# A change to a kernel

A Trainium2 kernel in raw Bass. Each change is traced through the code before it is run; then its result is given, and at the end why.

## The inputs

From the reference program:

~~~python
D_MODEL = 1024
BATCH = 1
SEQ = 256
DEPTH = 1
GRID_W = 64
CTX_LEN = 256
N_MIXERS = 2
MIXER_NA = 0
MIXER_CONV = 1
N_HEADS = 16
HEAD_DIM = D_MODEL // N_HEADS
WIN_ROWS = 8
WIN_COLS = 16
CONV_WIDTH = 31
N_EXPERTS = 32
TOP_K = 4
D_EXPERT = D_MODEL
SWIGLU_LIMIT = 7.0
SWIGLU_ALPHA = 1.702
EXPERT_BLOCK = 256
NORM_EPS = 1e-6
kernel_name = "hybrid_natten_conformer_moe_diffusion_block"
_drawn_inputs = setup_inputs
def setup_inputs(seed: int = 0) -> dict:
    key = jax.random.key(seed)
    ks = jax.random.split(key, 24)
    d, e, f = D_MODEL, N_EXPERTS, D_EXPERT
    n_na = len(range(MIXER_NA, DEPTH, N_MIXERS))
    n_conv = len(range(MIXER_CONV, DEPTH, N_MIXERS))
    nrm = lambda k, shp, s: jax.random.normal(k, shp, jnp.float32) * s
    return {
        'x': nrm(ks[0], (BATCH, SEQ, d), 1.0),
        'c': nrm(ks[1], (BATCH, d), 1.0),
        'ctx': nrm(ks[2], (BATCH, CTX_LEN, d), 1.0),
        'c_ctx': nrm(ks[3], (d,), 1.0),
        'w_ada': nrm(ks[4], (DEPTH, d, 6 * d), 0.5 * d ** -0.5),
        'b_ada': nrm(ks[5], (DEPTH, 6 * d), 0.01),
        'norm_g': 1.0 + nrm(ks[6], (DEPTH, 4, d), 0.1),
        'w_qkv': nrm(ks[7], (n_na, d, 3 * d), d ** -0.5),
        'w_o': nrm(ks[8], (n_na, d, d), d ** -0.5),
        'rpb': nrm(ks[9], (n_na, N_HEADS, 2 * WIN_ROWS - 1, 2 * WIN_COLS - 1), 0.1),
        'w_pw1': nrm(ks[10], (n_conv, d, 2 * d), d ** -0.5),
        'b_pw1': nrm(ks[11], (n_conv, 2 * d), 0.01),
        'w_dw': nrm(ks[12], (n_conv, CONV_WIDTH, d), CONV_WIDTH ** -0.5),
        'b_dw': nrm(ks[13], (n_conv, d), 0.01),
        'cn_g': 1.0 + nrm(ks[14], (n_conv, d), 0.1),
        'cn_b': nrm(ks[15], (n_conv, d), 0.01),
        'w_pw2': nrm(ks[16], (n_conv, d, d), d ** -0.5),
        'b_pw2': nrm(ks[17], (n_conv, d), 0.01),
        'w_router': nrm(ks[18], (DEPTH, d, e), d ** -0.5),
        'b_router': nrm(ks[19], (DEPTH, e), 0.01),
        'w_gu': nrm(ks[20], (DEPTH, e, d, 2 * f), d ** -0.5),
        'b_gu': nrm(ks[21], (DEPTH, e, 2 * f), 0.01),
        'w_down': nrm(ks[22], (DEPTH, e, f, d), f ** -0.5),
        'b_down': nrm(ks[23], (DEPTH, e, d), 0.01),
    }
def setup_inputs(seed=0):
    import zlib
    import numpy as np
    out = dict(_drawn_inputs(seed))
    spreads = {}
    factors = {'rpb': 3.64, 'b_router': 2.826, 'b_gu': 8.0, 'b_down': 8.0}
    for name, (base, spread) in spreads.items():
        noise = np.random.default_rng([zlib.crc32(name.encode()), seed]).standard_normal(out[name].shape)
        drawn = base * np.exp(spread * noise) if base else spread * noise
        out[name] = __import__('jax').numpy.asarray(drawn.astype(out[name].dtype))
    for name, factor in factors.items():
        out[name] = (out[name] * factor).astype(out[name].dtype)
    return out
~~~

## The kernel

This version passes the check below. Parts that the changes do not touch are left out, as marked.

~~~python
from contextlib import ExitStack
import concourse.bass as bass
from concourse import mybir
F32 = mybir.dt.float32
BF16 = mybir.dt.bfloat16
I32 = mybir.dt.int32
U32 = mybir.dt.uint32
ALU = mybir.AluOpType
ACT = mybir.ActivationFunctionType
AX = mybir.AxisListType
P = 128
D = 1024
KC = D // P
SEQ = 256
CTX = 256
TT = SEQ // P
TA = (SEQ + CTX) // P
KEYS = SEQ + CTX
HEADS = 16
HD = D // HEADS
GRID_W = 64
WIN_ROWS, WIN_COLS = 8, 16
RPB_R, RPB_C = 2 * WIN_ROWS - 1, 2 * WIN_COLS - 1
ROWS = SEQ // GRID_W
BROWS = ROWS + 2
E = 32
TOPK = 4
EPS = 1e-6
LIMIT = 7.0
ALPHA = 1.702
MASKED = -1e30
SLOTS = 64
BANK = 512
GU = 2 * D
UNIT = GU
UNITS = 12
UC = D // P
RING = 4
def build(nc, x, c_cols, ctx, w_ada, b_ada_cols, b_ada, norm_cols, norm_g, w_qkv, w_o, rpb,
          w_router, b_router, w_gu, b_gu, w_down, b_down, out):
    with ExitStack() as stack:
        def sb(name, shape, dt=F32):
            return stack.enter_context(nc.sbuf_tensor(name, shape, dt))
        def sem(name):
            return stack.enter_context(nc.semaphore(name))
        psum = stack.enter_context(nc.psum_tensor("psum", [P, 8, BANK], F32))
# ... lines 47 to 63 left out
        acc = parena[:, 12 * D:14 * D].rearrange("p (t n) -> p t n", t=TT)
        h2T = parena[:, 2 * D:4 * D].rearrange("p (k n) -> p k n", k=KC)
        bd_sb = parena[0:E, 12 * D:13 * D]
        eq, geq = (parena[:, 13 * D + i * 256:13 * D + (i + 1) * 256]
                   .rearrange("p (t k e) -> p t k e", t=TT, k=TOPK) for i in range(2))
        x_sb = sb("x_sb", [P, TT, D])
        h2 = sb("h2", [P, TT, D])
# ... lines 71 to 73 left out
        work = sb("work", [P, 6 * D])
# ... lines 75 to 79 left out
        square = work[:, 5 * D:6 * D]
        scaled = work[:, 3 * D:5 * D].rearrange("p (t n) -> p t n", t=TT)
        probsT = [a.rearrange("p (k n) -> p k n", k=TA) for a in (work[:, 5 * D:6 * D], parena[:, 0:D])]
        xg_sb, gate_sb, up_sb, sig_sb, hid_sb, y_sb = (work[:, i * BANK:(i + 1) * BANK] for i in range(6))
        xgT, hidT = (work[:, i * BANK:(i + 1) * BANK].rearrange("p (c h s) -> p c h s", c=KC // 2, h=2)
                     for i in (6, 7))
        sel = work[:, 8 * BANK:8 * BANK + TT * SLOTS].rearrange("p (t s) -> p t s", t=TT)
        sel_gate = work[:, 9 * BANK:9 * BANK + TT * 2 * SLOTS].rearrange("p (t c s) -> p t c s", t=TT, c=2)
        selT = work[:, 10 * BANK:10 * BANK + SEQ]
        bgu_raw = ring2[0:3 * E, :]
        bgu3 = sb("bgu3", [3 * E, GU], BF16)
        expert_no = sb("expert_no", [3 * E, 1])
        pick = sb("pick", [3 * E, SLOTS], BF16)
        wr_sb = sb("wr_sb", [P, KC, E])
        br_sb = sb("br_sb", [P, E])
        ident = sb("ident", [P, P])
        flip = sb("flip", [P, P])
        before = sb("before", [P, P])
        ones = sb("ones", [P, P])
        slot_no = sb("slot_no", [P, SEQ])
# ... lines 100 to 106 left out
        ss = sb("ss", [P, 12])
# ... lines 108 to 125 left out
        pos = sb("pos", [P, TT, E])
        nblk = sb("nblk", [1, E])
        one_row = sb("one_row", [1, E])
        cum = sb("cum", [1, E + 1])
        first_block = sb("first_block", [1, E + 1], I32)
# ... lines 131 to 138 left out
        squares, vars_ready, std_ready, rstd_ready, xn_ready = (
            sem(n) for n in ("squares", "vars_ready", "std_ready", "rstd_ready", "xn_ready"))
# ... lines 141 to 159 left out
        units_used, sel_ready, selT_ps, selT_sb = (
            sem(n) for n in ("units_used", "sel_ready", "selT_ps", "selT_sb"))
        xg_ps, xg_sb_ready, gu_ps, swiglu, sig_ready = (
            sem(n) for n in ("xg_ps", "xg_sb_ready", "gu_ps", "swiglu", "sig_ready"))
        xgT_ps, xgT_sb, hidT_ps, hidT_sb = (sem(n) for n in ("xgT_ps", "xgT_sb", "hidT_ps", "hidT_sb"))
        y_ps, y_ready, comb_ps, comb_taken = (
            sem(n) for n in ("y_ps", "y_ready", "comb_ps", "comb_taken"))
        fin_step, fin_ready = sem("fin_step"), sem("fin_ready")
        block = stack.enter_context(nc.Block())
        N_CONST = 12
        COUNTED = UNITS - 2
        XG, TURN, GATE, UP, YB, COMB, SELB = 0, 1, 2, 3, 4, 5, 7
        def unit_at(third, u):
            third, n = (third + u // 6) % 3, u % 6
            arena = parena if third == 2 else warena
            base = 0 if third == 2 else third * 6 * UNIT
            return arena[:, base + n * UNIT:base + (n + 1) * UNIT]
        def load_unit(sp, e, third, u):
            ex = bass.ds(e, 1)
            if u < KC:
                src = w_gu[ex, u * P:(u + 1) * P, :].rearrange("o p n -> (o p) n")
                dst = unit_at(third, u)
            else:
                f = 2 * (u - KC)
                src = w_down[ex, f * P:(f + 2) * P, :].rearrange("o (c p) n -> (o p) c n", c=2)
                dst = unit_at(third, u).rearrange("p (c n) -> p c n", c=2)
            sp.dma_start(dst, src).then_inc(unit_in[u], 16)
        def wait_unit_used(sp, u, blocks):
            if u == KC - 1:
                sp.wait_ge(gu_ps, 2 * blocks)
            elif u == UNITS - 1:
                sp.wait_ge(y_ps, blocks)
            else:
                sp.wait_ge(units_used, COUNTED * blocks + (u + 1 if u < KC else u))
        @block.sync
        def _(sp):
# ... lines 196 to 203 left out
            for b in range(6):
                if b >= 2:
                    sp.wait_ge(ada_used, 2 * (b - 1))
                sp.dma_start(qkv_blk[b], wq[:, :, b * BANK:(b + 1) * BANK]).then_inc(qkv_in[b], 16)
            sp.wait_ge(proj_ps, 8)
            for i in range(4):
# ... lines 210 to 216 left out
            sp.dma_start(wr_sb[:], w_router[0].rearrange("(k p) e -> p k e", p=P)).then_inc(tables_in, 16)
            sp.dma_start(br_sb[:], b_router.to_broadcast([P, E])).then_inc(tables_in, 16)
            sp.wait_ge(proj_ps, 16)
            sp.dma_start(wo_sb, w_o[0].rearrange("(k p) n -> p k n", p=P)).then_inc(wo_in, 16)
# ... lines 221 to 224 left out
            for part in range(3):
                sp.dma_start(bgu_raw[part * E:(part + 1) * E, :], b_gu).then_inc(bgu_in, 16)
            sp.wait_ge(scores_ps, HEADS)
            for u in range(KC, UNITS):
# ... lines 229 to 236 left out
                sp.wait_ge(unit_in[u], 16)
                load_unit(sp, 1, 2, u)
            def load_expert(e, third, units):
                before_last = sp.value_load(first_block[0:1, bass.ds(e - 1, 1)], min_val=0, max_val=4 * E)
                last = sp.value_load(first_block[0:1, bass.ds(e, 1)], min_val=1, max_val=4 * E)
                for u in units:
                    if u < 6:
                        wait_unit_used(sp, u + 6, before_last)
                    else:
                        wait_unit_used(sp, u - 6, last)
                    sp.wait_ge(unit_in[u], landed)
                    load_unit(sp, e, third, u)
                sp.reg_add(landed, landed, 16)
# ... lines 250 to 256 left out
            for t in range(TT):
                sp.wait_ge(fin_ready, t + 1)
                sp.dma_start(out[0, t * P:(t + 1) * P, :], h2[:, t, :]).then_inc(out_done, 16)
            sp.wait_ge(out_done, 16 * TT)
        @block.gpsimd
        def _(pool):
            made = 0
            def make(ins):
                nonlocal made
                made += 1
                ins.then_inc(const_ready, 1)
                pool.wait_ge(const_ready, made)
# ... lines 269 to 285 left out
            for i in range(4 * KC):
# ... lines 287 to 290 left out
                if i >= RING:
                    last = i - RING
                    pool.wait_ge(ada_step, (KC + 1) * (last // KC) + last % KC + 1)
                pool.dma_start(ring[i % RING], w_ada[0, k * P:(k + 1) * P, (2 + cb) * D:(3 + cb) * D]) \
                    .then_inc(ring_in[i % RING], 16)
# ... lines 296 to 315 left out
            def part_of(ins):
                nonlocal split
                split += 1
                ins.then_inc(bgu_step, 1)
                pool.wait_ge(bgu_step, split)
# ... lines 321 to 328 left out
        def _(pe):
            pe.wait_ge(const_ready, N_CONST)
            pe.wait_ge(silu_ready, 2)
            def turn_tokens(k):
                if k == 0:
                    pe.wait_ge(xn_ready, TA)
                if k >= 4:
                    pe.wait_ge(xT_dve if k % 2 == 0 else xT_act, k // 2 - 1)
                for t in range(TA):
                    mm = pe.transpose(psum[:, k % 4, t * P:(t + 1) * P], xn[:, t, k * P:(k + 1) * P], ident[:])
                mm.then_inc(xT_ps, 1)
# ... lines 340 to 353 left out
            def ada_sum(cb):
                pe.wait_ge(ada_step, (KC + 1) * (cb + 1))
                if cb >= 1:
                    pe.wait_ge(rows_ready, cb)
                for h in range(2):
                    mm = pe.matmul(psum[:, 6 + h, :], ones[:], ada_acc[:, h * BANK:(h + 1) * BANK],
                                   start=True, stop=True)
                mm.then_inc(ada_sum_ps, 1)
# ... lines 362 to 402 left out
            def turn_probs(h):
                pe.wait_ge(norm_ready, h + 1)
                if h >= 1:
                    pe.wait_ge(probsT_sb, h)
                for k in range(TA):
                    for t in range(TT):
                        o = (k % 2) * SEQ + t * P
                        mm = pe.transpose(psum[:, 4 + k // 2, o:o + P], probs[h % 2][:, t, k * P:(k + 1) * P], ident[:])
                mm.then_inc(probsT_ps, 1)
            def values(j):
                pe.wait_ge(probsT_sb, 2 * j + 2)
                if j < 2:
                    pe.wait_ge(rows_ready, 4)
                else:
                    pe.wait_ge(oT_ready, j - 1)
                for k in range(TA):
                    for o in range(2):
                        h = 2 * j + o
                        mm = pe.matmul(psum[o * HD:(o + 1) * HD, 6 + j % 2, 0:SEQ], v_sb[:, k, h * HD:(h + 1) * HD],
                                       probsT[o][:, k, :], start=(k == 0), stop=(k == TA - 1))
                mm.then_inc(pv_ps, 1)
# ... lines 424 to 439 left out
            for k in range(KC):
                if k >= 4:
                    pe.wait_ge(h2T_dve if k % 2 == 0 else h2T_act, k // 2 - 1)
                for t in range(TT):
                    mm = pe.transpose(psum[:, k % 4, t * P:(t + 1) * P], h2[:, t, k * P:(k + 1) * P], ident[:])
# ... lines 445 to 457 left out
            pe.matmul(psum[:, 5, 2 * E:3 * E], ones[:], member[:, 0, :], start=True, stop=False)
            pe.matmul(psum[:, 5, 2 * E:3 * E], ones[:], member[:, 1, :], start=False, stop=True).then_inc(pos_ps, 1)
            pe.wait_ge(gates_ready, TT)
            for t in range(TT):
# ... lines 462 to 467 left out
                    mm = pe.matmul(psum[:, 2 * t + h, :], gatesT[:, t * P:(t + 1) * P],
                                   bd_sb[:, h * BANK:(h + 1) * BANK], start=True, stop=True)
            mm.then_inc(bdown_ps, 1)
            def combine(g, n):
                t, h = n // 2, n % 2
                if n == 0:
                    pe.wait_ge(y_ready, g + 1)
                    pe.wait_ge(selT_sb, g + 1)
                pe.wait_ge(comb_taken, 4 * g + n + 3)
                half = slice(h * SLOTS, (h + 1) * SLOTS)
                pe.matmul(psum[:, COMB + h, :], selT[half, t * P:(t + 1) * P], y_sb[half, :],
                          start=True, stop=True).then_inc(comb_ps, 1)
            pe.wait_ge(blocks_ready, 1)
            pe.wait_ge(bgu_step, 6)
            pe.wait_ge(comb_taken, 4)
            def expert(e, third):
                unit = [unit_at(third, u) for u in range(UNITS)]
                g_first = pe.value_load(first_block[0:1, bass.ds(e, 1)], min_val=0, max_val=4 * E)
                g_end = pe.value_load(first_block[0:1, bass.ds(e + 1, 1)], min_val=1, max_val=4 * E)
                with pe.Fori(g_first, g_end) as g:
                    pe.wait_ge(sel_ready, g + 1)
                    pe.wait_ge(selT_sb, g + 1)
                    for t in range(TT):
                        mm = pe.transpose(psum[:, SELB, t * P:(t + 1) * P],
                                          sel_gate[:, t].rearrange("p c s -> p (c s)"), ident[:])
                    mm.then_inc(selT_ps, 1)
                    for t in range(TT):
                        for h in range(2):
                            mm = pe.matmul(psum[h * SLOTS:(h + 1) * SLOTS, XG, :], sel[:, t, :],
                                           h2[:, t, h * BANK:(h + 1) * BANK], start=(t == 0), stop=(t == TT - 1))
                    mm.then_inc(xg_ps, 1)
                    combine(g, 0)
                    pe.wait_ge(xg_sb_ready, g + 1)
                    for c in range(KC // 2):
                        mm = pe.transpose(psum[:, TURN, c * P:(c + 1) * P], xg_sb[:, c * P:(c + 1) * P], ident[:])
                    mm.then_inc(xgT_ps, 1)
                    combine(g, 1)
                    for b in range(2):
                        for h in range(2):
                            c0 = b * D + h * BANK
                            pe.matmul(psum[h * SLOTS:(h + 1) * SLOTS, GATE + b, :], pick[:], bgu3[:, c0:c0 + BANK],
                                      start=True, stop=False)
                    pe.wait_ge(xgT_sb, g + 1)
                    for k in range(KC):
                        pe.wait_ge(unit_in[k], 16 * e + 16)
                        for b in range(2):
                            for h in range(2):
                                c0 = b * D + h * BANK
                                mm = pe.matmul(psum[h * SLOTS:(h + 1) * SLOTS, GATE + b, :], xgT[:, k % 4, k // 4, :],
                                               unit[k][:, c0:c0 + BANK], start=False, stop=(k == KC - 1))
                            if k == KC - 1:
                                mm.then_inc(gu_ps, 1)
                        if k < KC - 1:
                            mm.then_inc(units_used, 1)
                    combine(g, 2)
                    combine(g, 3)
                    pe.wait_ge(swiglu, 4 * g + 4)
                    for c in range(KC // 2):
                        mm = pe.transpose(psum[:, TURN, c * P:(c + 1) * P], hid_sb[:, c * P:(c + 1) * P], ident[:])
                    mm.then_inc(hidT_ps, 1)
                    pe.wait_ge(hidT_sb, g + 1)
                    for f in range(KC):
                        if f % 2 == 0:
                            pe.wait_ge(unit_in[KC + f // 2], 16 * e + 16)
                        for h in range(2):
                            mm = pe.matmul(psum[h * SLOTS:(h + 1) * SLOTS, YB, :], hidT[:, f % 4, f // 4, :],
                                           unit[KC + f // 2][:, (f % 2) * D + h * BANK:(f % 2) * D + (h + 1) * BANK],
                                           start=(f == 0), stop=(f == KC - 1))
                        if f == KC - 1:
                            mm.then_inc(y_ps, 1)
                        elif f % 2 == 1:
                            mm.then_inc(units_used, 1)
            with pe.Fori(0, E // 3) as i:
                for r in range(3):
                    expert(pe.snap(3 * i + r), 2 * r % 3)
            for e in range(E - E % 3, E):
                expert(e, 2 * e % 3)
            total = pe.value_load(first_block[0:1, E:E + 1], min_val=1, max_val=4 * E)
            for n in range(4):
                combine(total, n)
        @block.scalar
        def _(act):
            act.wait_ge(consts_in, 48)
            act.activation(csig[:], c_sb[:], ACT.Sigmoid).then_inc(csig_ready, 1)
            for t in range(TA):
# ... lines 553 to 557 left out
                if t > 0:
                    act.wait_ge(squares, t)
                act.activation(square, src, ACT.Square, accum_out=ss[:, t:t + 1]).then_inc(squares, 1)
            def deviation(n, lo, hi):
                act.wait_ge(vars_ready, n)
                act.activation(std[:, lo:hi], var[:, lo:hi], ACT.Sqrt).then_inc(std_ready, 1)
            deviation(1, 0, TA)
            for k in range(1, KC, 2):
                act.wait_ge(xT_ps, k + 1)
                act.copy(hT[:, k, :], psum[:, k % 4, :]).then_inc(xT_act, 1)
            act.wait_ge(xT_act, KC // 2)
            act.wait_ge(a1_ready, 2)
# ... lines 570 to 574 left out
            for n in range(24):
# ... lines 576 to 583 left out
                ins.then_inc(proj_sb, 1)
            def take_heads(j):
                act.wait_ge(pv_ps, j + 1)
                act.copy(oT[:, j, :], psum[:, 6 + j % 2, 0:SEQ]).then_inc(oT_ready, 1)
            for h in range(HEADS):
                act.wait_ge(negmax_ready, h + 1)
# ... lines 590 to 593 left out
                for t in range(TT):
                    act.activation(probs[h % 2][:, t, :], psum[:, 2 * (h % 2) + t, :], ACT.Exp,
                                   bias=negmax[:, h, t:t + 1],
                                   accum_out=psumexp[:, h, t:t + 1]).then_inc(probs_ready, 1)
                if h >= 3 and h % 2 == 1:
                    take_heads((h - 3) // 2)
            take_heads(KC - 1)
            for t in range(TT):
                act.wait_ge(attn_out_ps, t + 1)
                act.wait_ge(squares, TA + t)
                act.activation(square, psum[:, 4 + 2 * t:6 + 2 * t, :].rearrange("p b n -> p (b n)"), ACT.Square,
                               accum_out=ss[:, 4 + t:5 + t]).then_inc(squares, 1)
            deviation(2, 4, 6)
            for t in range(TT):
                act.wait_ge(x1_ready, t + 1)
                act.wait_ge(squares, TA + 2 + t)
                act.activation(square, x_sb[:, t, :], ACT.Square, accum_out=ss[:, 6 + t:7 + t]).then_inc(squares, 1)
            deviation(3, 6, 8)
            for k in range(1, KC, 2):
                act.wait_ge(h2T_ps, k + 1)
                act.copy(h2T[:, k, :], psum[:, k % 4, 0:SEQ]).then_inc(h2T_act, 1)
            act.wait_ge(route, 1)
            for t in range(TT):
                act.activation(e4[:, t, :], top8[:, t, 0:TOPK], ACT.Exp, bias=ntop[:, t:t + 1],
                               accum_out=e4s[:, t:t + 1]).then_inc(top_exp, 1)
            act.wait_ge(blocks_ready, 1)
            act.wait_ge(bdown_ps, 1)
            for t in range(TT):
                for h in range(2):
                    act.copy(acc[:, t, h * BANK:(h + 1) * BANK], psum[:, 2 * t + h, :]).then_inc(comb_taken, 1)
            turned = psum[:, TURN, :].rearrange("p (c h s) -> p c h s", c=KC // 2, h=2)
            with act.Fori(0, E) as e:
                g_first = act.value_load(first_block[0:1, bass.ds(e, 1)], min_val=0, max_val=4 * E)
                g_end = act.value_load(first_block[0:1, bass.ds(e + 1, 1)], min_val=1, max_val=4 * E)
                with act.Fori(g_first, g_end) as g:
                    act.wait_ge(xg_ps, g + 1)
                    act.copy(xg_sb, psum[:, XG, :]).then_inc(xg_sb_ready, 1)
                    act.wait_ge(xgT_ps, g + 1)
                    act.copy(xgT, turned).then_inc(xgT_sb, 1)
                    act.wait_ge(swiglu, 4 * g + 1)
                    act.activation(sig_sb, gate_sb, ACT.Sigmoid, scale=ALPHA).then_inc(sig_ready, 1)
                    act.wait_ge(hidT_ps, g + 1)
                    act.copy(hidT, turned).then_inc(hidT_sb, 1)
                    act.wait_ge(y_ps, g + 1)
                    act.copy(y_sb, psum[:, YB, :]).then_inc(y_ready, 1)
            for t in range(TT):
                act.wait_ge(fin_step, t + 1)
                act.wait_ge(squares, TA + 4 + t)
                act.activation(square, acc[:, t, :], ACT.Square, accum_out=ss[:, 8 + t:9 + t]).then_inc(squares, 1)
            deviation(4, 8, 10)
        @block.vector
        def _(dve):
            def inverse_deviation(n, n_squares, lo, hi):
                dve.wait_ge(squares, n_squares)
                dve.tensor_scalar(var[:, lo:hi], ss[:, lo:hi], 1.0 / D, EPS, ALU.mult, ALU.add).then_inc(vars_ready, 1)
                dve.wait_ge(std_ready, n)
                dve.reciprocal(rstd[:, lo:hi], std[:, lo:hi]).then_inc(rstd_ready, 1)
                dve.wait_ge(rstd_ready, n)
# ... lines 652 to 656 left out
            for t in range(TA):
                src = x_sb[:, t, :] if t < TT else ctx_sb[:, t - TT, :]
                dve.tensor_scalar(xn[:, t, :], src, rstd[:, t:t + 1], None, ALU.mult).then_inc(xn_ready, 1)
            def take_tokens(k):
                dve.wait_ge(xT_ps, k + 1)
                dve.tensor_copy(hT[:, k, :], psum[:, k % 4, :]).then_inc(xT_dve, 1)
# ... lines 663 to 669 left out
            dve.tensor_tensor(ada[:].rearrange("p (b c) v -> p b c v", b=4), adaT,
                              bac[:].rearrange("p (b c) -> p b c", b=4).unsqueeze(3).to_broadcast([P, 4, 4, 2]),
                              ALU.add).then_inc(a1_ready, 1)
            dve.wait_ge(a1_ready, 1)
            dve.scalar_tensor_tensor(out=a1[:], in0=ada[:, KC:2 * KC, :], scalar=1.0,
                                     in1=ng0[:].unsqueeze(2).to_broadcast([P, KC, 2]),
                                     op0=ALU.add, op1=ALU.mult).then_inc(a1_ready, 1)
            dve.wait_ge(a1_ready, 2)
            dve.wait_ge(xT_dve, KC // 2)
            for v in range(2):
                for k in range(0, KC, 2):
                    half = hT[:, k, v * SEQ:(v + 1) * SEQ]
                    dve.tensor_scalar(half, half, a1[:, k, v:v + 1], ada[:, k, v:v + 1],
                                      ALU.mult, ALU.add).then_inc(hT_dve, 1)
            step = 0
            for cb in range(4):
# ... lines 686 to 740 left out
            for t in range(TT):
# ... lines 742 to 744 left out
                dve.wait_ge(res_step, t + 1)
                dve.tensor_tensor(x_sb[:, t, :], scaled[:, t, :], x_sb[:, t, :], ALU.add).then_inc(x1_ready, 1)
            inverse_deviation(3, TA + 4, 6, 8)
            dve.wait_ge(bgu_step, 6)
            for t in range(TT):
# ... lines 750 to 752 left out
                dve.wait_ge(res_step, TT + t + 1)
                dve.tensor_tensor(h2[:, t, :], scaled[:, t, :], sh2_row, ALU.add).then_inc(h2_ready, 1)
            for k in range(0, KC, 2):
                dve.wait_ge(h2T_ps, k + 1)
                dve.tensor_copy(h2T[:, k, :], psum[:, k % 4, 0:SEQ]).then_inc(h2T_dve, 1)
            steps = [1]
            def routed(ins):
                steps[0] += 1
                ins.then_inc(route_step, 1)
                dve.wait_ge(route_step, steps[0] - 1)
# ... lines 763 to 766 left out
            for t in range(TT):
                routed(dve.max(top8[:, t, :], logits[:, t, :]))
                routed(dve.max_index(idx8[:, t, :], top8[:, t, :], logits[:, t, :]))
            dve.tensor_scalar(ntop[:], top8[:, :, 0], -1.0, None, ALU.mult).then_inc(route, 1)
            routed(dve.tensor_copy(idxf[:], idx8[:]))
            for t in range(TT):
                routed(dve.tensor_tensor(eq[:, t], slot_no[:, 0:E].unsqueeze(1).to_broadcast([P, TOPK, E]),
                                         idxf[:, t, 0:TOPK].unsqueeze(2).to_broadcast([P, TOPK, E]), ALU.is_equal))
                dve.tensor_reduce(member[:, t, :], eq[:, t].rearrange("p k e -> p e k"), AX.X,
                                  ALU.add).then_inc(member_ready, 1)
            dve.wait_ge(top_exp, TT)
            routed(dve.reciprocal(e4r[:], e4s[:]))
            routed(dve.tensor_tensor(g4[:], e4[:], e4r[:].unsqueeze(2).to_broadcast([P, TT, TOPK]), ALU.mult))
            for t in range(TT):
                routed(dve.tensor_tensor(geq[:, t], eq[:, t], g4[:, t, :].unsqueeze(2).to_broadcast([P, TOPK, E]),
                                         ALU.mult))
                dve.tensor_reduce(gates[:, t, :], geq[:, t].rearrange("p k e -> p e k"), AX.X,
                                  ALU.add).then_inc(gates_ready, 1)
            dve.wait_ge(pos_ps, 1)
            dve.wait_ge(member_ready, TT)
            routed(dve.scalar_tensor_tensor(out=pos[:], in0=psum[:, 5, 0:TT * E].rearrange("p (t e) -> p t e", t=TT),
                                            scalar=1.0, in1=member, op0=ALU.add, op1=ALU.mult))
            routed(dve.tensor_scalar(pos[:], pos[:], -1.0, None, ALU.add))
            counts = psum[0:1, 5, 2 * E:3 * E]
            routed(dve.tensor_scalar(nblk[:], counts, float(SLOTS), 1.0, ALU.is_gt, ALU.add))
            for more in range(2, SEQ // SLOTS):
                routed(dve.scalar_tensor_tensor(out=nblk[:], in0=counts, scalar=float(more * SLOTS), in1=nblk[:],
                                                op0=ALU.is_gt, op1=ALU.add))
            routed(dve.memset(one_row[:], 1.0))
            routed(dve.memset(cum[:, 0:1], 0.0))
            routed(dve.tensor_tensor_scan(cum[:, 1:E + 1], one_row[:], nblk[:], 0.0, ALU.mult, ALU.add))
            routed(dve.tensor_copy(first_block[:], cum[:]))
            dve.wait_ge(gatesT_ps, 1)
            dve.tensor_copy(gatesT, psum[0:E, 6, 0:SEQ]).then_inc(gatesT_sb, 1)
            dve.memset(y_sb, 0.0).then_inc(y_ready, 1)
            dve.memset(selT, 0.0).then_inc(selT_sb, 1)
            dve.memset(one_row[:], 1.0).then_inc(units_used, COUNTED)
            dve.wait_ge(selT_sb, 1)
            dve.wait_ge(y_ready, 1)
            dve.wait_ge(route_step, steps[0] - 1)
            dve.memset(cum[:, 0:1], 0.0).then_inc(blocks_ready, 1)
            def add_rows(g, part):
                for n in part:
                    t, h = n // 2, n % 2
                    a = acc[:, t, h * BANK:(h + 1) * BANK]
                    dve.wait_ge(comb_ps, 4 * g + n + 1)
                    dve.wait_ge(comb_taken, 4 * g + n + 1)
                    dve.tensor_tensor(a, psum[:, COMB + h, :], a, ALU.add).then_inc(comb_taken, 1)
            with dve.Fori(0, E) as e:
                g_first = dve.value_load(first_block[0:1, bass.ds(e, 1)], min_val=0, max_val=4 * E)
                g_end = dve.value_load(first_block[0:1, bass.ds(e + 1, 1)], min_val=1, max_val=4 * E)
                with dve.Fori(g_first, g_end) as g:
                    j0 = nc.s_assert_within((g - g_first) * SLOTS, 0, SEQ - SLOTS,
                                            skip_runtime_bounds_check_because="an expert has at most SEQ / SLOTS blocks")
                    for t in range(TT):
                        dve.tensor_scalar(sel[:, t, :], slot_no[:, bass.ds(j0, SLOTS)], pos[:, t, bass.ds(e, 1)],
                                          None, ALU.is_equal)
                        dve.tensor_scalar(sel_gate[:, t], slot_no[:, bass.ds(j0, SLOTS)].unsqueeze(1)
                                          .to_broadcast([P, 2, SLOTS]), pos[:, t, bass.ds(e, 1)],
                                          gates[:, t, bass.ds(e, 1)], ALU.is_equal, ALU.mult)
                    dve.tensor_scalar(pick[:], expert_no[:].to_broadcast([3 * E, SLOTS]),
                                      slot_no[0:3 * E, bass.ds(e, 1)], None, ALU.is_equal).then_inc(sel_ready, 1)
                    add_rows(g, (0, 1))
                    dve.wait_ge(gu_ps, 2 * g + 1)
                    dve.tensor_scalar(gate_sb, psum[:, GATE, :], LIMIT, None, ALU.min).then_inc(swiglu, 1)
                    dve.wait_ge(gu_ps, 2 * g + 2)
                    dve.tensor_scalar(up_sb, psum[:, UP, :], LIMIT, -LIMIT, ALU.min, ALU.max).then_inc(swiglu, 1)
                    dve.wait_ge(sig_ready, g + 1)
                    dve.tensor_tensor(sig_sb, gate_sb, sig_sb, ALU.mult).then_inc(swiglu, 1)
                    dve.wait_ge(swiglu, 4 * g + 3)
                    dve.scalar_tensor_tensor(out=hid_sb, in0=up_sb, scalar=1.0, in1=sig_sb,
                                             op0=ALU.add, op1=ALU.mult).then_inc(swiglu, 1)
                    add_rows(g, (2, 3))
                    dve.wait_ge(selT_ps, g + 1)
                    dve.tensor_copy(selT, psum[:, SELB, 0:SEQ]).then_inc(selT_sb, 1)
            total = dve.value_load(first_block[0:1, E:E + 1], min_val=1, max_val=4 * E)
            add_rows(total, range(4))
            for t in range(TT):
                dve.wait_ge(comb_taken, 4 * total + 8)
                dve.memset(ntop[:, t:t + 1], 0.0).then_inc(fin_step, 1)
            inverse_deviation(4, TA + 6, 8, 10)
            for t in range(TT):
                dve.scalar_tensor_tensor(out=acc[:, t, :], in0=acc[:, t, :], scalar=rstd[:, 8 + t:9 + t],
                                         in1=g2_row[:], op0=ALU.mult, op1=ALU.mult).then_inc(fin_step, 1)
                dve.wait_ge(fin_step, TT + t + 1)
                dve.tensor_tensor(h2[:, t, :], acc[:, t, :], x_sb[:, t, :], ALU.add).then_inc(fin_ready, 1)
def kernel(**inputs):
    import numpy as np
    import concourse.bacc as bacc
    from concourse.bass_utils import run_bass_kernel_spmd as run
    a = {n: np.asarray(v) for n, v in inputs.items()}
    def cols(v):
        return np.ascontiguousarray(np.moveaxis(v.reshape(v.shape[:-1] + (-1, P)), -1, 0))
    host = {
# ... lines 861 to 880 left out
    for name, v in host.items():
        arrays[f"in_{name}"] = np.ascontiguousarray(v)
        args.append(nc.dram_tensor(f"in_{name}", v.shape, F32, kind="ExternalInput").ap())
    out = nc.dram_tensor("out_0", (1, SEQ, D), F32, kind="ExternalOutput").ap()
# ... lines 885 to 888 left out
~~~

## The check

Each version is built for the chip and then run in the instruction-level simulator with its race detector on. The run must end, and the outputs must be finite and agree with the reference within bounds. A version can fail by a data race, a semaphore race, a deadlock, NaN or inf, wrong values, a read of memory that it has not written, or a refusal by the build. The simulator fills memory that was never written with NaN and refuses most reads of bytes that still belong to an earlier tile.

## Change 1, to the kernel above

~~~diff
--- before.py
+++ after.py
@@ -29,7 +29,11 @@
 LIMIT = 7.0
 ALPHA = 1.702
 MASKED = -1e30
-SLOTS = 64
+SLOTS = 32
+PARTS = P // SLOTS
+PW = D // PARTS
+PC = PW // P
+BLOCKS = E + TOPK * SEQ // SLOTS
 BANK = 512
 GU = 2 * D
 UNIT = GU
@@ -80,11 +84,11 @@
         square = work[:, 5 * D:6 * D]
         scaled = work[:, 3 * D:5 * D].rearrange("p (t n) -> p t n", t=TT)
         probsT = [a.rearrange("p (k n) -> p k n", k=TA) for a in (work[:, 5 * D:6 * D], parena[:, 0:D])]
-        xg_sb, gate_sb, up_sb, sig_sb, hid_sb, y_sb = (work[:, i * BANK:(i + 1) * BANK] for i in range(6))
-        xgT, hidT = (work[:, i * BANK:(i + 1) * BANK].rearrange("p (c h s) -> p c h s", c=KC // 2, h=2)
+        xg_sb, gate_sb, up_sb, sig_sb, hid_sb, y_sb = (work[:, i * BANK:i * BANK + PW] for i in range(6))
+        xgT, hidT = (work[:, i * BANK:i * BANK + PW].rearrange("p (c q s) -> p c q s", c=PC, q=PARTS)
                      for i in (6, 7))
         sel = work[:, 8 * BANK:8 * BANK + TT * SLOTS].rearrange("p (t s) -> p t s", t=TT)
-        sel_gate = work[:, 9 * BANK:9 * BANK + TT * 2 * SLOTS].rearrange("p (t c s) -> p t c s", t=TT, c=2)
+        sel_gate = work[:, 9 * BANK:9 * BANK + TT * P].rearrange("p (t q s) -> p t q s", t=TT, q=PARTS)
         selT = work[:, 10 * BANK:10 * BANK + SEQ]
         bgu_raw = ring2[0:3 * E, :]
         bgu3 = sb("bgu3", [3 * E, GU], BF16)
@@ -166,9 +170,12 @@
             sem(n) for n in ("y_ps", "y_ready", "comb_ps", "comb_taken"))
         fin_step, fin_ready = sem("fin_step"), sem("fin_ready")
         block = stack.enter_context(nc.Block())
+        last_comb = (4, 0)
         N_CONST = 12
         COUNTED = UNITS - 2
-        XG, TURN, GATE, UP, YB, COMB, SELB = 0, 1, 2, 3, 4, 5, 7
+        XG_SEL, TURN, GATE_UP, YB, COMB = 0, 1, 2, 3, 4
+        xg_at, selT_at = psum[:, XG_SEL, 0:PW], psum[:, XG_SEL, PW:PW + SEQ]
+        turn_at, y_at = psum[:, TURN, 0:PW], psum[:, YB, 0:PW]
         def unit_at(third, u):
             third, n = (third + u // 6) % 3, u % 6
             arena = parena if third == 2 else warena
@@ -186,7 +193,7 @@
             sp.dma_start(dst, src).then_inc(unit_in[u], 16)
         def wait_unit_used(sp, u, blocks):
             if u == KC - 1:
-                sp.wait_ge(gu_ps, 2 * blocks)
+                sp.wait_ge(gu_ps, blocks)
             elif u == UNITS - 1:
                 sp.wait_ge(y_ps, blocks)
             else:
@@ -237,8 +244,8 @@
                 sp.wait_ge(unit_in[u], 16)
                 load_unit(sp, 1, 2, u)
             def load_expert(e, third, units):
-                before_last = sp.value_load(first_block[0:1, bass.ds(e - 1, 1)], min_val=0, max_val=4 * E)
-                last = sp.value_load(first_block[0:1, bass.ds(e, 1)], min_val=1, max_val=4 * E)
+                before_last = sp.value_load(first_block[0:1, bass.ds(e - 1, 1)], min_val=0, max_val=BLOCKS)
+                last = sp.value_load(first_block[0:1, bass.ds(e, 1)], min_val=1, max_val=BLOCKS)
                 for u in units:
                     if u < 6:
                         wait_unit_used(sp, u + 6, before_last)
@@ -468,71 +475,67 @@
                     mm = pe.matmul(psum[:, 2 * t + h, :], gatesT[:, t * P:(t + 1) * P],
                                    bd_sb[:, h * BANK:(h + 1) * BANK], start=True, stop=True)
             mm.then_inc(bdown_ps, 1)
-            def combine(g, n):
-                t, h = n // 2, n % 2
-                if n == 0:
+            def part_rows(q):
+                return slice(q * SLOTS, (q + 1) * SLOTS)
+            def combine(g, t, bank=COMB):
+                if t == 0:
                     pe.wait_ge(y_ready, g + 1)
                     pe.wait_ge(selT_sb, g + 1)
-                pe.wait_ge(comb_taken, 4 * g + n + 3)
-                half = slice(h * SLOTS, (h + 1) * SLOTS)
-                pe.matmul(psum[:, COMB + h, :], selT[half, t * P:(t + 1) * P], y_sb[half, :],
-                          start=True, stop=True).then_inc(comb_ps, 1)
+                if bank == COMB:
+                    pe.wait_ge(comb_taken, 2 * g + t + 2)
+                for q in range(PARTS):
+                    mm = pe.matmul(psum[:, bank + q, 0:PW], selT[part_rows(q), t * P:(t + 1) * P],
+                                   y_sb[part_rows(q), :], start=True, stop=True)
+                mm.then_inc(comb_ps, 1)
             pe.wait_ge(blocks_ready, 1)
             pe.wait_ge(bgu_step, 6)
-            pe.wait_ge(comb_taken, 4)
+            pe.wait_ge(comb_taken, TT)
+            gate_up = psum[:, GATE_UP, :].rearrange("p (b n) -> p b n", b=2)
+            def gate_and_up(rows, q):
+                return rows.rearrange("p (b n) -> p b n", b=2)[:, :, q * PW:(q + 1) * PW]
             def expert(e, third):
                 unit = [unit_at(third, u) for u in range(UNITS)]
-                g_first = pe.value_load(first_block[0:1, bass.ds(e, 1)], min_val=0, max_val=4 * E)
-                g_end = pe.value_load(first_block[0:1, bass.ds(e + 1, 1)], min_val=1, max_val=4 * E)
+                g_first = pe.value_load(first_block[0:1, bass.ds(e, 1)], min_val=0, max_val=BLOCKS)
+                g_end = pe.value_load(first_block[0:1, bass.ds(e + 1, 1)], min_val=1, max_val=BLOCKS)
                 with pe.Fori(g_first, g_end) as g:
                     pe.wait_ge(sel_ready, g + 1)
                     pe.wait_ge(selT_sb, g + 1)
                     for t in range(TT):
-                        mm = pe.transpose(psum[:, SELB, t * P:(t + 1) * P],
-                                          sel_gate[:, t].rearrange("p c s -> p (c s)"), ident[:])
+                        mm = pe.transpose(selT_at[:, t * P:(t + 1) * P],
+                                          sel_gate[:, t].rearrange("p q s -> p (q s)"), ident[:])
                     mm.then_inc(selT_ps, 1)
                     for t in range(TT):
-                        for h in range(2):
-                            mm = pe.matmul(psum[h * SLOTS:(h + 1) * SLOTS, XG, :], sel[:, t, :],
-                                           h2[:, t, h * BANK:(h + 1) * BANK], start=(t == 0), stop=(t == TT - 1))
+                        for q in range(PARTS):
+                            mm = pe.matmul(xg_at[part_rows(q), :], sel[:, t, :],
+                                           h2[:, t, q * PW:(q + 1) * PW], start=(t == 0), stop=(t == TT - 1))
                     mm.then_inc(xg_ps, 1)
                     combine(g, 0)
                     pe.wait_ge(xg_sb_ready, g + 1)
-                    for c in range(KC // 2):
-                        mm = pe.transpose(psum[:, TURN, c * P:(c + 1) * P], xg_sb[:, c * P:(c + 1) * P], ident[:])
+                    for c in range(PC):
+                        mm = pe.transpose(turn_at[:, c * P:(c + 1) * P], xg_sb[:, c * P:(c + 1) * P], ident[:])
                     mm.then_inc(xgT_ps, 1)
-                    combine(g, 1)
-                    for b in range(2):
-                        for h in range(2):
-                            c0 = b * D + h * BANK
-                            pe.matmul(psum[h * SLOTS:(h + 1) * SLOTS, GATE + b, :], pick[:], bgu3[:, c0:c0 + BANK],
-                                      start=True, stop=False)
+                    for q in range(PARTS):
+                        pe.matmul(gate_up[part_rows(q)], pick[:], gate_and_up(bgu3[:], q), start=True, stop=False)
                     pe.wait_ge(xgT_sb, g + 1)
                     for k in range(KC):
                         pe.wait_ge(unit_in[k], 16 * e + 16)
-                        for b in range(2):
-                            for h in range(2):
-                                c0 = b * D + h * BANK
-                                mm = pe.matmul(psum[h * SLOTS:(h + 1) * SLOTS, GATE + b, :], xgT[:, k % 4, k // 4, :],
-                                               unit[k][:, c0:c0 + BANK], start=False, stop=(k == KC - 1))
-                            if k == KC - 1:
-                                mm.then_inc(gu_ps, 1)
-                        if k < KC - 1:
-                            mm.then_inc(units_used, 1)
-                    combine(g, 2)
-                    combine(g, 3)
+                        for q in range(PARTS):
+                            mm = pe.matmul(gate_up[part_rows(q)], xgT[:, k % PC, k // PC, :],
+                                           gate_and_up(unit[k], q), start=False, stop=(k == KC - 1))
+                        mm.then_inc(units_used if k < KC - 1 else gu_ps, 1)
+                    combine(g, 1)
                     pe.wait_ge(swiglu, 4 * g + 4)
-                    for c in range(KC // 2):
-                        mm = pe.transpose(psum[:, TURN, c * P:(c + 1) * P], hid_sb[:, c * P:(c + 1) * P], ident[:])
+                    for c in range(PC):
+                        mm = pe.transpose(turn_at[:, c * P:(c + 1) * P], hid_sb[:, c * P:(c + 1) * P], ident[:])
                     mm.then_inc(hidT_ps, 1)
                     pe.wait_ge(hidT_sb, g + 1)
                     for f in range(KC):
                         if f % 2 == 0:
                             pe.wait_ge(unit_in[KC + f // 2], 16 * e + 16)
-                        for h in range(2):
-                            mm = pe.matmul(psum[h * SLOTS:(h + 1) * SLOTS, YB, :], hidT[:, f % 4, f // 4, :],
-                                           unit[KC + f // 2][:, (f % 2) * D + h * BANK:(f % 2) * D + (h + 1) * BANK],
-                                           start=(f == 0), stop=(f == KC - 1))
+                        for q in range(PARTS):
+                            c0 = (f % 2) * D + q * PW
+                            mm = pe.matmul(y_at[part_rows(q), :], hidT[:, f % PC, f // PC, :],
+                                           unit[KC + f // 2][:, c0:c0 + PW], start=(f == 0), stop=(f == KC - 1))
                         if f == KC - 1:
                             mm.then_inc(y_ps, 1)
                         elif f % 2 == 1:
@@ -542,9 +545,9 @@
                     expert(pe.snap(3 * i + r), 2 * r % 3)
             for e in range(E - E % 3, E):
                 expert(e, 2 * e % 3)
-            total = pe.value_load(first_block[0:1, E:E + 1], min_val=1, max_val=4 * E)
-            for n in range(4):
-                combine(total, n)
+            total = pe.value_load(first_block[0:1, E:E + 1], min_val=1, max_val=BLOCKS)
+            for t in range(TT):
+                combine(total, t, last_comb[t])
         @block.scalar
         def _(act):
             act.wait_ge(consts_in, 48)
@@ -619,15 +622,15 @@
             act.wait_ge(blocks_ready, 1)
             act.wait_ge(bdown_ps, 1)
             for t in range(TT):
-                for h in range(2):
-                    act.copy(acc[:, t, h * BANK:(h + 1) * BANK], psum[:, 2 * t + h, :]).then_inc(comb_taken, 1)
-            turned = psum[:, TURN, :].rearrange("p (c h s) -> p c h s", c=KC // 2, h=2)
+                act.copy(acc[:, t, :], psum[:, 2 * t:2 * t + 2, :].rearrange("p b n -> p (b n)")) \
+                    .then_inc(comb_taken, 1)
+            turned = turn_at.rearrange("p (c q s) -> p c q s", c=PC, q=PARTS)
             with act.Fori(0, E) as e:
-                g_first = act.value_load(first_block[0:1, bass.ds(e, 1)], min_val=0, max_val=4 * E)
-                g_end = act.value_load(first_block[0:1, bass.ds(e + 1, 1)], min_val=1, max_val=4 * E)
+                g_first = act.value_load(first_block[0:1, bass.ds(e, 1)], min_val=0, max_val=BLOCKS)
+                g_end = act.value_load(first_block[0:1, bass.ds(e + 1, 1)], min_val=1, max_val=BLOCKS)
                 with act.Fori(g_first, g_end) as g:
                     act.wait_ge(xg_ps, g + 1)
-                    act.copy(xg_sb, psum[:, XG, :]).then_inc(xg_sb_ready, 1)
+                    act.copy(xg_sb, xg_at).then_inc(xg_sb_ready, 1)
                     act.wait_ge(xgT_ps, g + 1)
                     act.copy(xgT, turned).then_inc(xgT_sb, 1)
                     act.wait_ge(swiglu, 4 * g + 1)
@@ -635,7 +638,7 @@
                     act.wait_ge(hidT_ps, g + 1)
                     act.copy(hidT, turned).then_inc(hidT_sb, 1)
                     act.wait_ge(y_ps, g + 1)
-                    act.copy(y_sb, psum[:, YB, :]).then_inc(y_ready, 1)
+                    act.copy(y_sb, y_at).then_inc(y_ready, 1)
             for t in range(TT):
                 act.wait_ge(fin_step, t + 1)
                 act.wait_ge(squares, TA + 4 + t)
@@ -788,10 +791,12 @@
                                             scalar=1.0, in1=member, op0=ALU.add, op1=ALU.mult))
             routed(dve.tensor_scalar(pos[:], pos[:], -1.0, None, ALU.add))
             counts = psum[0:1, 5, 2 * E:3 * E]
-            routed(dve.tensor_scalar(nblk[:], counts, float(SLOTS), 1.0, ALU.is_gt, ALU.add))
-            for more in range(2, SEQ // SLOTS):
-                routed(dve.scalar_tensor_tensor(out=nblk[:], in0=counts, scalar=float(more * SLOTS), in1=nblk[:],
-                                                op0=ALU.is_gt, op1=ALU.add))
+            begun = geq[0:1].rearrange("p t k e -> p (t k e)").rearrange("p (e n) -> p e n", e=E)
+            routed(dve.tensor_tensor(begun, counts.unsqueeze(2).to_broadcast([1, E, SEQ // SLOTS]),
+                                     slot_no[0:1, 0:SEQ:SLOTS].unsqueeze(1).to_broadcast([1, E, SEQ // SLOTS]),
+                                     ALU.is_gt))
+            routed(dve.tensor_reduce(nblk[:], begun, AX.X, ALU.add))
+            routed(dve.tensor_scalar(nblk[:], nblk[:], 1.0, None, ALU.max))
             routed(dve.memset(one_row[:], 1.0))
             routed(dve.memset(cum[:, 0:1], 0.0))
             routed(dve.tensor_tensor_scan(cum[:, 1:E + 1], one_row[:], nblk[:], 0.0, ALU.mult, ALU.add))
@@ -805,16 +810,15 @@
             dve.wait_ge(y_ready, 1)
             dve.wait_ge(route_step, steps[0] - 1)
             dve.memset(cum[:, 0:1], 0.0).then_inc(blocks_ready, 1)
-            def add_rows(g, part):
-                for n in part:
-                    t, h = n // 2, n % 2
-                    a = acc[:, t, h * BANK:(h + 1) * BANK]
-                    dve.wait_ge(comb_ps, 4 * g + n + 1)
-                    dve.wait_ge(comb_taken, 4 * g + n + 1)
-                    dve.tensor_tensor(a, psum[:, COMB + h, :], a, ALU.add).then_inc(comb_taken, 1)
+            def add_rows(g, t, bank=COMB):
+                a = acc[:, t, :].rearrange("p (q n) -> p q n", q=PARTS)
+                dve.wait_ge(comb_ps, 2 * g + t + 1)
+                dve.wait_ge(comb_taken, 2 * g + t + 1)
+                dve.tensor_tensor(a, psum[:, bank:bank + PARTS, 0:PW], a, ALU.add) \
+                    .then_inc(comb_taken, 1)
             with dve.Fori(0, E) as e:
-                g_first = dve.value_load(first_block[0:1, bass.ds(e, 1)], min_val=0, max_val=4 * E)
-                g_end = dve.value_load(first_block[0:1, bass.ds(e + 1, 1)], min_val=1, max_val=4 * E)
+                g_first = dve.value_load(first_block[0:1, bass.ds(e, 1)], min_val=0, max_val=BLOCKS)
+                g_end = dve.value_load(first_block[0:1, bass.ds(e + 1, 1)], min_val=1, max_val=BLOCKS)
                 with dve.Fori(g_first, g_end) as g:
                     j0 = nc.s_assert_within((g - g_first) * SLOTS, 0, SEQ - SLOTS,
                                             skip_runtime_bounds_check_because="an expert has at most SEQ / SLOTS blocks")
@@ -822,27 +826,26 @@
                         dve.tensor_scalar(sel[:, t, :], slot_no[:, bass.ds(j0, SLOTS)], pos[:, t, bass.ds(e, 1)],
                                           None, ALU.is_equal)
                         dve.tensor_scalar(sel_gate[:, t], slot_no[:, bass.ds(j0, SLOTS)].unsqueeze(1)
-                                          .to_broadcast([P, 2, SLOTS]), pos[:, t, bass.ds(e, 1)],
+                                          .to_broadcast([P, PARTS, SLOTS]), pos[:, t, bass.ds(e, 1)],
                                           gates[:, t, bass.ds(e, 1)], ALU.is_equal, ALU.mult)
                     dve.tensor_scalar(pick[:], expert_no[:].to_broadcast([3 * E, SLOTS]),
                                       slot_no[0:3 * E, bass.ds(e, 1)], None, ALU.is_equal).then_inc(sel_ready, 1)
-                    add_rows(g, (0, 1))
-                    dve.wait_ge(gu_ps, 2 * g + 1)
-                    dve.tensor_scalar(gate_sb, psum[:, GATE, :], LIMIT, None, ALU.min).then_inc(swiglu, 1)
-                    dve.wait_ge(gu_ps, 2 * g + 2)
-                    dve.tensor_scalar(up_sb, psum[:, UP, :], LIMIT, -LIMIT, ALU.min, ALU.max).then_inc(swiglu, 1)
+                    add_rows(g, 0)
+                    dve.wait_ge(gu_ps, g + 1)
+                    dve.tensor_scalar(gate_sb, psum[:, GATE_UP, 0:PW], LIMIT, None, ALU.min).then_inc(swiglu, 1)
+                    dve.tensor_scalar(up_sb, psum[:, GATE_UP, PW:2 * PW], LIMIT, -LIMIT, ALU.min, ALU.max).then_inc(swiglu, 1)
                     dve.wait_ge(sig_ready, g + 1)
                     dve.tensor_tensor(sig_sb, gate_sb, sig_sb, ALU.mult).then_inc(swiglu, 1)
                     dve.wait_ge(swiglu, 4 * g + 3)
                     dve.scalar_tensor_tensor(out=hid_sb, in0=up_sb, scalar=1.0, in1=sig_sb,
                                              op0=ALU.add, op1=ALU.mult).then_inc(swiglu, 1)
-                    add_rows(g, (2, 3))
+                    add_rows(g, 1)
                     dve.wait_ge(selT_ps, g + 1)
-                    dve.tensor_copy(selT, psum[:, SELB, 0:SEQ]).then_inc(selT_sb, 1)
-            total = dve.value_load(first_block[0:1, E:E + 1], min_val=1, max_val=4 * E)
-            add_rows(total, range(4))
-            for t in range(TT):
-                dve.wait_ge(comb_taken, 4 * total + 8)
+                    dve.tensor_copy(selT, selT_at).then_inc(selT_sb, 1)
+            total = dve.value_load(first_block[0:1, E:E + 1], min_val=1, max_val=BLOCKS)
+            for t in range(TT):
+                add_rows(total, t, last_comb[t])
+                dve.wait_ge(comb_taken, 2 * total + 3 + t)
                 dve.memset(ntop[:, t:t + 1], 0.0).then_inc(fin_step, 1)
             inverse_deviation(4, TA + 6, 8, 10)
             for t in range(TT):
~~~

### Trace

**1. Hunks, in order.**
- Constants: `SLOTS` 64→32; new `PARTS`=4, `PW`=256, `PC`=2, `BLOCKS`=32+4·256/32=64.
- Views of `work`: six [128,256] buffers, `xgT`/`hidT` as [128,2,4,32], `sel_gate` as [128,2,4,32].
- PSUM map: bank 0 holds xg (0:256) and selT (256:512); 1 TURN; 2 gate and up; 3 y; 4–7 COMB. `last_comb = (4, 0)`.
- `wait_unit_used`: `gu_ps` counts one per block.
- `value_load` limits become `BLOCKS`.
- PE: `combine(g, t, bank)`, four row tiles and four banks; transposes, xg, gate/up and down matmuls in four quadrants.
- ACT: two `acc` copies instead of four; narrower copies.
- DVE block count: `begun` over `geq`, reduce, max.
- DVE `add_rows(g, t, bank)`, SwiGLU reads, `selT` copy.
- DVE tail: each `fin_step` follows its own `add_rows`, with wait `2 * total + 3 + t` instead of one wait for all four adds.

**2. Block count.** Is 64 enough? The counts sum to 1024 over 32 experts; the sum of max(1, ceil(n/32)) is at most 32+32=64. `begun` has TT·TOPK·E=256 elements, viewed as 32×8. Thresholds `slot_no[0:1, 0:SEQ:SLOTS]` are 0, 32, …, 224, so the reduce gives ceil(n/32): n=33 gives 2, n=256 gives 8, and n=0 is raised to 1. `counts` is the only PSUM tensor input.

`begun` overwrites `geq`, which the gates reduces read earlier on the same VectorE queue. That queue is strict FIFO, and the Trainium skill's VectorE page has the next op start after the pipe empties; what orders those reads before the write here is `routed`'s wait on the `pos` steps that stand between them. `routed` waits on each step, covering the read-after-write from `begun` to `nblk`. `acc` overlays `geq`, but ACT first waits for `blocks_ready`, which follows the last `route_step` wait. This closes.

**3. Layout.** xg row 32q+s, column n is model column 256q+n. Transposing chunk c puts model column 256q+128c+p at `xgT[p, c, q, s]`. For k=5 the code reads `xgT[:, 1, 2, :]`, which is 512+128=640=5·128. k=0 gives (0,0), k=7 gives (1,3): 768+128=896. The down product uses the same mapping for f and `c0 = (f % 2) * D + q * PW`. Gate and up: `gate_and_up` yields [.,2,256], 512 columns, one bank; VectorE reads `0:PW` and `PW:2 * PW`. Correct.

**4. Accumulation bits.** Does one start erase another group? `start=True` clears a bank for the quadrants written. xg part q owns quadrant q of bank 0, t=0 starts and t=1 adds; the selT transposes in that bank finish earlier and only their bits, not data, are cleared. Bank 2 has one group per quadrant, started by the `pick` matmul and ended at k=7. Bank 3 likewise. `combine` uses row tiles at partitions 0, 32, 64, 96, which the TensorE page allows, each into its own bank `bank + q`, so row tiles never share a bank. No fault.

**5. Shared bank 0.** Can ACT's read of `xg_at` meet VectorE's read of `selT_at`? ACT's copy increments `xg_sb_ready`; PE then transposes, ACT copies `xgT`, PE computes gate/up and raises `gu_ps`; VectorE waits `gu_ps >= g + 1` well before copying `selT_at`. They are ordered. Block g+1 writes bank 0 after `selT_sb >= g + 2`: the memset gives 1, and block g's copy gives g+2. Closed. Bank 2's readers finish before `swiglu` reaches 4g+4, which PE awaits.

**6. Combine counts.** ACT supplies `comb_taken`=2. Let n=2g+t.
- n=0: PE waits 2, satisfied by ACT; VectorE waits `comb_ps` 1 and adds, giving 3.
- n=1: PE waits 3, met only by that add.
- n=20 (g=10): PE waits 22 = 2+20, all earlier adds.

`add_rows` waits for `comb_taken >= n + 1`; after add n−2 the value is 2+(n−1)=n+1, so the earlier add to the same `acc[:, t]` has ended. PE reaches gate/up before `combine(g, 1)`, and VectorE performs add (g,0) before waiting for `gu_ps`: no cycle. `units_used` gets 7+3=10 = `COUNTED`; `gu_ps` gets 1. `selT` is rewritten only after `add_rows(g, 1)`, hence after `combine(g, 1)` completed. `y_sb` is rewritten after `y_ps`, which follows both combines on PE, whose matmuls complete in order.

First trip: `combine(0, ·)` reads the zeros memset into `selT` and all 256 columns of `y_sb`.

**7. Last combines and banks 0–3.** `combine(total, 0)` waits `y_ready >= total + 1` and `selT_sb >= total + 1`, so ACT has read banks 1 and 3 and VectorE bank 0; bank 2 was released by `swiglu`. `combine(total, 1, 0)` may therefore write banks 0–3, and it skips the `comb_taken` wait. It follows directly on the PE queue and needs no add. VectorE add (total,0) reads banks 4–7, disjoint. PSUM is clean.

**8. What does the early `fin_step` release?** After add (total,0), `comb_taken` is 2·total+3, which meets `dve.wait_ge(comb_taken, 2 * total + 3 + t)` for t=0. The memset then raises `fin_step` to 1. ACT proceeds on `act.wait_ge(fin_step, t + 1)` and `act.wait_ge(squares, TA + 4 + t)`, then runs `act.activation(square, acc[:, t, :], ...)`.

Its input `acc[:, 0]` is complete. Its output is `square = work[:, 5 * D:6 * D]`, columns 5120:6144 on all partitions. Does anything live there? `selT = work[:, 10 * BANK:10 * BANK + SEQ]` is columns 5120:5376. The overlap is real.

Who may still read `selT`? `combine(total, 1, 0)` reads `selT[part_rows(q), P:2 * P]`, columns 5248:5376, for all four q. The chain to ACT's write is `comb_ps >= 2 * total + 1` (the end of `combine(total, 0)`) → add → memset → `fin_step` 1. None of it waits for `comb_ps` 2·total+2, the end of `combine(total, 1)`. ACT's `squares` value 8 comes from its own earlier squares. Thus a PE read and an ACT write of columns 5248:5376 have no order.

Before the change, `dve.wait_ge(comb_taken, 4 * total + 8)` stood before the first memset, so every add, and every combine behind it, had ended before ACT wrote `square`. That order was removed for t=0. The second square is safe: `fin_step` 2 follows add (total,1).

**9. Could timing hide it?** The add and memset give the PE time to finish, so values may come out right. That does not create an order, and a race detector examines order.

**10. Remaining tail.** `acc[:, 1]` is added while ACT squares `acc[:, 0]`: disjoint. `inverse_deviation(4, TA + 6, 8, 10)` still waits for both squares. `kernel` is partly left out; the verdict does not depend on those lines.

**11. Weighing.** Layout, bank sharing, counts and operands close. The one fault is the unordered pair on `selT`/`square` after the last block, present for any routing because the final combines always run. The forecast is a data race in SBUF.

Verdict before the run: it fails with a data race (chance of passing: 6 in 100).

### Result

The version failed with a data race.

~~~text
RaceCondition: Single-core race (core 0)
WRITE(work) without proper synchronization with prior op READ(work) which is PE instruction #4834, but this WRITE is only synchronized with PE instructions through #4833.
Prior Instruction I-2280 :  PE Matmult out=[dt.float32@psum_set:[[4096, 128], [1, 256]]] in=[dt.float32@work_set+2560:[[6144, 32], [1, 256]], dt.float32@work_set+5248:[[6144, 32], [1, 128]]] start_tensor_calc=True stop_tensor_calc=True tile_size=(32, 128) tile_position=(0, 0) 
Current Instruction I-2536 : ACT Activation wait:S[squares]>=8 out=[dt.float32@work_set+5120:[[6144, 128], [1, 1024]], dt.float32@ss_set+8:[[12, 128], [1, 1]]] in=[dt.float32@parena_set+12288:[[14336, 128], [1, 1024]], 0, 1, 0] func=ActivationFunctionType.Square  update:S[squares]++1
~~~

## Trying a fix

Step 8 found this: #4834 is the first matmul of `combine(total, 1, 0)`, reading `work` from 5248, while #4833 ends `combine(total, 0)`; the ACT square writes from 5120 after `squares` 8. The first `fin_step` must also follow `comb_ps` at `2 * total + 2`.

~~~diff
--- before.py
+++ after.py
@@ -847,4 +847,5 @@
                 add_rows(total, t, last_comb[t])
                 dve.wait_ge(comb_taken, 2 * total + 3 + t)
+                dve.wait_ge(comb_ps, 2 * total + TT)
                 dve.memset(ntop[:, t:t + 1], 0.0).then_inc(fin_step, 1)
             inverse_deviation(4, TA + 6, 8, 10)
~~~

Both final combines now end before the first memset raises `fin_step`, so neither square can overtake a read of `selT`. The first square may still run beside add (total,1). The count is reachable: `combine(total, 1, 0)` waits for no add, and `comb_ps` ends at 2·total+2, so no cycle arises. The values are unchanged. The remaining risk is a second fault in the tail that the first stop hid; the counts and bank releases there close. Chance of passing: 92 in 100.

The patched version passed the check.

The run confirms that the added wait on `comb_ps` removes the race and that the counts are reachable; the patched version was not run on a chip. It cures the fault and keeps the split `fin_step`, giving up overlap of the first square with `combine(total, 1, 0)`. "must also follow" holds only while that square writes over `selT`: a scratch that no pending matmul reads would do too.

## Why change 1 failed

Engines that share memory need an order between a read and a later write; the Trainium skill's architecture page calls unsynchronised access to the same memory a real hazard. Before the change, the wait for all four final adds stood before either final square and protected `selT`. Whether the add and memset always leave PE time to finish on a chip was not run.

The trace in hindsight. Step 8 decided it, and its account of the released square held. Step 7's bank argument fits the PSUM output of the reported matmul. Step 9's doubt, that timing might hide the pair, is settled for the checker: it objects anyway. Step 2 gives only part of the page it cites, which adds that an op not held may start earlier, but its finding was not needed for the outcome. Step 2's thresholds rest on left-out lines, those that fill `slot_no`; the verdict did not. The patched version keeps the layout, counts and bank sharing that steps 2 to 7 closed, so those doubts are settled for the simulator.

To carry over. When a final wait for all pieces is split into one wait per piece, list every buffer the released engine reads or writes, discarded outputs included. In SBUF, check each overlay of its writes against what the still-pending pieces read or write, and each of its reads against what they write; in PSUM, check each bank and quadrant that both touch, reads against reads included.
